# A change to a kernel

A Trainium2 kernel in Tile. Each change is traced through the code before it is run; then its result is given, and at the end why.

## The inputs

From the reference program:

~~~python
D_MODEL = 1024
BATCH = 1
SEQ = 1024
DEPTH = 2
DEC_BATCH = 8
DEC_SEQ = 8
PAST_LEN = 1024
PAGE_SIZE = 128
N_META = 16
N_EVEN = (DEPTH + 1) // 2
N_ODD = DEPTH // 2
D_SSM = D_MODEL // 2
SSM_GROUP = 16
N_SSM_GROUPS = D_SSM // SSM_GROUP
SSM_STATE = 64
HEAD_DIM = 64
N_Q_HEADS = (D_MODEL // 2) // HEAD_DIM
N_KV_HEADS = 2
GQ = N_Q_HEADS // N_KV_HEADS
D_Q = N_Q_HEADS * HEAD_DIM
D_KV = N_KV_HEADS * HEAD_DIM
D_IN_MIX = D_SSM + D_Q + 2 * D_KV
D_OUT_MIX = D_SSM + D_Q
WINDOW = 128
BLOCK = 128
N_BUCKETS = 32
MAX_DISTANCE = 128
CONV_DIM = D_MODEL
CONV_WIDTH = 31
D_FF = 2816
FFN_CONV_WIDTH = 3
EPS = 1e-6
NEG_INF = -1e30
kernel_name = 'hybrid_s5_swa_conformer_decode_step'
_first_inputs = setup_inputs
_narrow_inputs = setup_inputs
~~~

The reference program's inputs, by name, type and shape:

~~~text
x_prompt: float32 [1, 1024, 1024]
x_sample: float32 [8, 8, 1024]
state_ssm_re: float32 [1, 8, 32, 64]
state_ssm_im: float32 [1, 8, 32, 64]
cache_swa_k: float32 [1, 8, 128, 2, 64]
cache_swa_v: float32 [1, 8, 128, 2, 64]
state_conv: float32 [1, 8, 30, 1024]
state_ffn: float32 [2, 8, 2, 2816]
meta_tokens: float32 [16, 1024]
g_mix: float32 [2, 1024]
g_ffn: float32 [2, 1024]
g_final: float32 [1024]
w_in_mix: float32 [1, 1024, 1280]
ssm_lambda_re: float32 [1, 32, 64]
ssm_lambda_im: float32 [1, 32, 64]
ssm_log_step: float32 [1, 32]
ssm_b_re: float32 [1, 32, 64, 16]
ssm_b_im: float32 [1, 32, 64, 16]
ssm_c_re: float32 [1, 32, 16, 64]
ssm_c_im: float32 [1, 32, 16, 64]
ssm_d: float32 [1, 512]
ssm_w_glu: float32 [1, 512, 512]
ssm_b_glu: float32 [1, 512]
rel_bias: float32 [32, 8]
attn_sinks: float32 [1, 8]
w_out_mix: float32 [1, 1024, 1024]
conv_w_pw1: float32 [1, 1024, 2048]
conv_w_dw: float32 [1, 31, 1024]
conv_b_dw: float32 [1, 1024]
conv_ln_g: float32 [1, 1024]
conv_ln_b: float32 [1, 1024]
conv_w_pw2: float32 [1, 1024, 1024]
ffn_w_up: float32 [2, 1024, 5632]
ffn_w_conv: float32 [2, 3, 2816]
ffn_b_conv: float32 [2, 2816]
ffn_w_down: float32 [2, 2816, 1024]
~~~

## The kernel

This version passes the check below. Parts that the changes do not touch are left out, as marked.

~~~python
import math
from contextlib import ExitStack
import numpy as np
import concourse.bass as bass
import concourse.tile as tile
from concourse import mybir
from concourse._compat import with_exitstack
from concourse.masks import make_identity
F32 = mybir.dt.float32
F32R = mybir.dt.float32r
AF = mybir.ActivationFunctionType
OP = mybir.AluOpType
AX = mybir.AxisListType
PSUM = bass.MemoryType.PSUM
DRAM = bass.MemoryType.DRAM
P = 128
# ... lines 17 to 19 left out
NF = DFF // P
# ... lines 21 to 24 left out
HD = 64
# ... lines 26 to 28 left out
NEG = -1e30
INMIX = 1280
NK = 138
NKP = 130
# ... lines 33 to 38 stand in the diff
    def __init__(self, name, n, np_, col0):
# ... lines 40 to 43 left out
        self.col0 = col0
# ... lines 45 to 47 left out
        self.nk = nk
# ... lines 49 to 58 left out
class Pair:
    def __init__(self, a, b):
        self.units = [a, b]
# ... lines 62 to 67 left out
def dap(t, off, dims):
    return bass.AP(tensor=t.tensor, offset=t.offset + off, ap=dims)
class Trunk:
    def __init__(self, ctx, tc, a, o, stop=None, dbg=None):
        self.ctx, self.tc, self.nc = ctx, tc, tc.nc
        self.a, self.o = a, o
        self.A = Stream("A", 528, 528, 0)
# ... lines 75 to 81 stand in the diff
        mk = lambda name, bufs=1, **k: ctx.enter_context(
            tc.tile_pool(name=name, bufs=bufs, reuse_waits="tile", **k))
        self.dram = ctx.enter_context(tc.tile_pool(name="dram", bufs=1, space=DRAM))
        self.psu = ctx.enter_context(tc.tile_pool(name="psu", bufs=3, space=PSUM))
        self.psb = ctx.enter_context(tc.tile_pool(name="psb", bufs=2, space=PSUM))
        self.const = mk("const")
        self.xa = mk("xa")
        self.xb = mk("xb")
# ... lines 90 to 97 stand in the diff
        self.xfD = f("xfD", [P, 2 * 16 * P])
        self.eD = f("eD", [P, 2 * 16 * P])
        self.tD = f("tD", [P, 2 * 16 * 132])
        self.yD = f("yD", [512, 8 * NK])
        self.qD = f("qD", [4, P, 1104])
        self.xbD = f("xbD", [P, KT * 576])
        self.xaD = f("xaD", [P, KT * 528])
        self.bD = f("bD", [8, P, 384])
# ... lines 106 to 111 stand in the diff
    def bank(self, name="bk"):
        return self.psb.tile([P, 512], F32, tag="b", name=name)
    def xtile(self, s, k):
        return (self.xA if s is self.A else self.xB)[:, k, :]
    def actpair(self, kind, k, n, rows=P):
        hi = self.act.tile([P, 576], F32R, tag=f"{kind}{k}h", name=f"{kind}{k}h")
        lo = self.act.tile([P, 576], F32R, tag=f"{kind}{k}l", name=f"{kind}{k}l")
        return hi[:, :n], lo[:, :n]
# ... lines 120 to 130 stand in the diff
    def split(self, src, hi, lo, scale=None, first=None, then=None):
# ... lines 132 to 204 left out
    def mm(self, units):
# ... lines 206 to 214 left out
        nk = units[0].w.nk
        for k in range(nk):
            for u, act, ps in zip(units, acts, out):
# ... lines 218 to 222 left out
                for pi, (wt, xt) in enumerate(((whi, hi), (whi, lo), (wlo, hi))):
                    for ch in range(2):
                        nc.tensor.matmul(ps[:, ch, :c], wt, xt[:, ch * c:(ch + 1) * c],
                                         start=(k == 0 and pi == 0), stop=(k == nk - 1 and pi == 2))
            for u in units if len(units) == 1 else ():
# ... lines 228 to 234 stand in the diff
        for ent in list(self.bg):
            ent[2] += 0.5 * ent[1]
            while ent[2] >= 1:
                ent[2] -= 1
                try:
                    next(ent[0])
                except StopIteration:
                    self.bg.remove(ent)
                    break
    def add_bg(self, gen, rate=1.0):
        self.bg.append([gen, rate, 0.0])
# ... lines 246 to 248 left out
    def rstd(self, ssq, out):
        nc = self.nc
        n = ssq.shape[-1]
        v, y, w, t = (self.small([P, n], nm) for nm in ("v", "y", "w", "t"))
        V = nc.vector
        V.tensor_scalar(v, ssq, 1.0 / D, EPS, op0=OP.mult, op1=OP.add)
        i32 = mybir.dt.int32
        V.tensor_scalar(y.bitcast(i32), v.bitcast(i32), -0.5, 1597463007.0, op0=OP.mult, op1=OP.add)
        for c in (1.0, 0.25, 0.0625):
            V.tensor_tensor(w, y, v, op=OP.mult)
            V.scalar_tensor_tensor(t, y, c, w, op0=OP.mult, op1=OP.mult)
            V.scalar_tensor_tensor(y, t, -3.0, y, op0=OP.add, op1=OP.mult)
        V.tensor_scalar(out, y, -0.125, None, op0=OP.mult)
    def tok_sums(self, s, acc):
        nc = self.nc
        ps = self.psu.tile([P, 2, 512], F32, tag="u", name="psum_s")
# ... lines 265 to 271 left out
        ps = self.psu.tile([P, 2, 512], F32, tag="u", name="psum_r")
# ... lines 273 to 284 left out
        hf = self.t_tile(s.n, "hf")
# ... lines 286 to 299 left out
    def norm(self, s, gcol, kind, st, wait=4):
        for _ in range(wait):
# ... lines 302 to 304 left out
        for _ in range(5):
# ... lines 306 to 314 left out
    def epi_res(self, s, m, st=None):
# ... lines 316 to 325 left out
        self.ident = c.tile([P, P], F32, name="ident", tag="ident")
        self.ones = c.tile([P, P], F32, name="ones", tag="ones")
        self.onesm = c.tile([P, P], F32, name="onesm", tag="onesm")
        self.pt = c.tile([P, 512], F32, name="pt", tag="pt")
        self.hbglu = c.tile([P, 4], F32, name="hbglu", tag="hbglu")
        self.hlng = c.tile([P, 8], F32, name="hlng", tag="hlng")
        self.hlnb = c.tile([P, 8], F32, name="hlnb", tag="hlnb")
# ... lines 333 to 337 left out
    def load_x(self, s):
        nc, a = self.nc, self.a
        xp, xs, meta = a["x_prompt"][0], a["x_sample"].rearrange("b t d -> (b t) d"), a["meta_tokens"]
        kind = "a" if s is self.A else "y"
        self.xrow = []
        for t in range(5):
            for hf in range(2):
                i = 2 * t + hf
                v = self.act.tile([P, 576], F32, tag=f"{kind}{i // 2}{'hl'[i % 2]}", name="xrow")[:, :512]
                cs = slice(512 * hf, 512 * hf + 512)
                if s is self.A and t == 0:
                    nc.sync.dma_start(v[0:NMETA], meta[:, cs])
                    nc.sync.dma_start(v[NMETA:P], xp[0:P - NMETA, cs])
                elif s is self.B and t == 4:
                    nc.sync.dma_start(v[0:64], xp[960:1024, cs])
                    nc.sync.dma_start(v[64:128], xs[:, cs])
                else:
# ... lines 355 to 361 stand in the diff
            self.xA = x
        else:
            self.xB = x
        rows = self.xrow
        ssq = self.const.tile([P, 2, 5], F32, name="ssq" + s.name, tag="ssq" + s.name)
        for t, off in enumerate(s.toks):
            lo = 512 if t == 4 else off
            hi = min(off + P, s.n)
            for hf in range(2):
# ... lines 371 to 388 stand in the diff
        out = self.h0A if s is self.A else self.h0B
        for k in range(KT):
            self.make_h(s, R, self.pc["g_mix"], "a" if s is self.A else "y", k, out)
            yield
    def load_params(self):
        nc, a = self.nc, self.a
        rows = [("g_mix", 16), ("g_ffn", 16), ("g_final", 8), ("ssm_b_glu", 4), ("ssm_d", 4),
# ... lines 396 to 423 stand in the diff
        return self.xb.tile([P, KT, 576], F32, name="xB", tag="xB")
    def spill(self, s):
        t, d = (self.xA, self.xaD) if s is self.A else (self.xB, self.xbD)
# ... lines 427 to 436 left out
    def cmul(self, eng, outr, outi, ar, ai, br, bi, t, u, neg_i=False):
        eng.tensor_tensor(t, ar, br, op=OP.mult)
        eng.tensor_tensor(u, ai, bi, op=OP.mult)
        eng.tensor_tensor(outr, t, u, op=OP.subtract)
        eng.tensor_tensor(t, ar, bi, op=OP.mult)
        eng.tensor_tensor(u, ai, br, op=OP.mult)
        if neg_i:
            self.nc.vector.scalar_tensor_tensor(outi, t, -1.0, u, op0=OP.mult, op1=OP.subtract)
        else:
            eng.tensor_tensor(outi, t, u, op=OP.add)
    def exp_acc(self, out, x, n, r, q):
        V = self.nc.vector
        magic = 12582912.0
        V.tensor_scalar(n, x, 1.0 / math.log(2.0), magic, op0=OP.mult, op1=OP.add)
        V.tensor_scalar(n, n, magic, None, op0=OP.subtract)
        l1 = math.floor(math.log(2.0) * 2 ** 15) / 2 ** 15
# ... lines 453 to 469 stand in the diff
        self.mask16 = pp.tile([P, 16], F32, name="mask16", tag="mask16")
    def prep_loads2(self):
        nc, a, pp = self.nc, self.a, self.prep
        for ri, bn in enumerate(("ssm_b_re", "ssm_b_im")):
            nc.sync.dma_start(self.bt[:, ri], dap(a[bn], 0, [[16, P], [2048, 16], [1, 16]]))
        nc.sync.dma_start(self.mask16, a["c_mask16"])
        self.cns = self.prep.tile([P, 2, 4, P], F32, name="cn", tag="cn")
        for ri, cnm in enumerate(("ssm_c_re", "ssm_c_im")):
# ... lines 478 to 480 left out
        self.h0n = self.prep.tile([P, 2, P], F32, name="h0n", tag="h0n")
        nc.sync.dma_start(self.h0n[:, 0], dap(a["state_ssm_re"], 0, [[P, P], [1, P]]))
        nc.sync.dma_start(self.h0n[:, 1], dap(a["state_ssm_im"], 0, [[P, P], [1, P]]))
    def s5_prep1(self):
        nc = self.nc
# ... lines 486 to 493 stand in the diff
        pl = pp.tile([P, 20, 16], F32, name="pl", tag="pl")
# ... lines 495 to 506 stand in the diff
        for cc in (c1, c2, c3):
            V.scalar_tensor_tensor(th, nn, -cc, th, op0=OP.mult, op1=OP.add)
        lim = 3.1415925
        V.tensor_scalar(th, th, lim, -lim, op0=OP.min, op1=OP.max)
        V.scalar_tensor_tensor(t1, th, -1.0, th, op0=OP.mult, op1=OP.max)
# ... lines 512 to 584 stand in the diff
        def renorm(r, i):
            G.tensor_tensor(q1, r, r, op=OP.mult)
# ... lines 587 to 602 left out
        for _ in range(3):
# ... lines 604 to 606 left out
        w1 = tz[:, 0:256].rearrange("p (a b) -> p a b", a=16)
        w2 = tz[:, 256:512].rearrange("p (a b) -> p a b", a=16)
        ta = pp.tile([P, 2, 16, 16], F32, name="ta", tag="ta")
        tb = pp.tile([P, 2, 16, 9], F32, name="tb", tag="tb")
        for tt, base in ((ta, 0), (tb, 4)):
# ... lines 612 to 615 left out
            while n < tt.shape[3]:
                m = min(n, tt.shape[3] - n)
                bc = lambda ri: e[:, base + lvl, ri, :].unsqueeze(2).to_broadcast([P, 16, m])
                self.cmul(G, tt[:, 0, :, n:n + m], tt[:, 1, :, n:n + m], tt[:, 0, :, 0:m], tt[:, 1, :, 0:m],
# ... lines 620 to 627 stand in the diff
            x1 = self.t_tile(576, "x1").rearrange("p (g m c) -> p g m c", g=4, m=9)
# ... lines 629 to 636 left out
            V.scalar_tensor_tensor(ee[:, 1].rearrange("p g m c -> p (g m c)"),
# ... lines 638 to 644 stand in the diff
                for ri in range(2):
                    nc.tensor.matmul(ps[gi * 32:(gi + 1) * 32, 0:P], bd[:, ri, 4 * j + gi, :],
# ... lines 647 to 653 left out
            for s in range(8):
# ... lines 655 to 672 stand in the diff
                    nc.tensor.transpose(ps[:, gi * P:(gi + 1) * P],
# ... lines 674 to 690 stand in the diff
        sp = self.s5p
        SA = self.area(self.A)
# ... lines 693 to 699 stand in the diff
        m_ = lambda i: SA[:, 1 + i % 2, :512].rearrange("p (g q) -> p g q", g=4)
        x_ = lambda i: SA[:, 3 + i % 2, :4 * NKP].rearrange("p (r g k) -> p r g k", r=2, g=2)
        h_ = lambda i: SA[:, 5 + i % 2, :4 * NK].rearrange("p (r g k) -> p r g k", r=2, g=2)
# ... lines 703 to 709 stand in the diff
            nc.sync.dma_start(SA[:, 1 + i % 2, :512], dap(self.mD, 4 * i * P, [[4096, P], [1, 512]]))
            nc.sync.dma_start(flat3(e_(i)), half(self.eD, i, P))
        def stage1(i):
            u, xf, T, X = u_(i), xf_(i), t_(i), x_(i)
            pr, pi = self.bank("xr"), self.bank("xi")
            for ri, ps in ((0, pr), (1, pi)):
                for gl in range(2):
                    for g2 in range(2):
                        nc.tensor.matmul(ps[g2 * 64:(g2 + 1) * 64, gl * NK:(gl + 1) * NK],
                                         xf[:, ri, gl, g2 * 64:(g2 + 1) * 64], u[:, 2 * gl + g2, :],
                                         start=True, stop=True)
            vr = pr[:, :2 * NK].rearrange("p (g k) -> p g k", g=2)
            vi = pi[:, :2 * NK].rearrange("p (g k) -> p g k", g=2)
            co, si = T[:, 0, :, 1:NKP + 1], T[:, 1, :, 1:NKP + 1]
            t1 = self.t_tile(2 * NKP, "t1").rearrange("p (g k) -> p g k", g=2)
            t2 = self.t_tile(2 * NKP, "t2").rearrange("p (g k) -> p g k", g=2)
            V.tensor_tensor(X[:, 0], vr[:, :, :NKP], co, op=OP.mult)
            V.tensor_tensor(t2, vr[:, :, :NKP], si, op=OP.mult)
            V.tensor_tensor(X[:, 1], vi[:, :, :NKP], co, op=OP.mult)
            V.tensor_tensor(t1, vi[:, :, :NKP], si, op=OP.mult)
            nc.scalar.copy(self.xs[:, 0, 2 * i:2 * i + 2, :], vr[:, :, NKP:NK])
            nc.scalar.copy(self.xs[:, 1, 2 * i:2 * i + 2, :], vi[:, :, NKP:NK])
            V.tensor_tensor(X[:, 1], X[:, 1], t2, op=OP.subtract)
            V.tensor_tensor(X[:, 0], X[:, 0], t1, op=OP.add)
        def stage2(i):
            T, X, H = t_(i), x_(i), h_(i)
# ... lines 736 to 740 left out
            t1 = self.t_tile(2 * NKP, "d1").rearrange("p (g k) -> p g k", g=2)
# ... lines 742 to 748 stand in the diff
            V.tensor_tensor(t1, si, X[:, 1], op=OP.mult)
            V.tensor_tensor(hi, hi, t2, op=OP.add)
# ... lines 751 to 754 left out
        def stage3(i, g2, ys):
            u, m1, E, H = u_(i), m_(i), e_(i), h_(i)
            ps = self.bank("yps")
            hs = slice(64 * g2, 64 * g2 + 64)
            for gl in range(2):
                out = ps[:, gl * NK:(gl + 1) * NK]
                nc.tensor.matmul(out, m1[:, 2 * gl + g2, :], u[:, 2 * gl + g2, :], start=True, stop=False)
                nc.tensor.matmul(out, E[hs, 0, gl, :], H[hs, 0, gl, :], start=False, stop=False)
                nc.tensor.matmul(out, E[hs, 1, gl, :], H[hs, 1, gl, :], start=False, stop=True)
            nc.scalar.copy(ys.rearrange("p (l h) k -> p l h k", h=2)[:, :, g2, :],
# ... lines 765 to 791 stand in the diff
        hs = self.t_tile(256, "hs").rearrange("p (r b g) -> p r b g", r=2, b=8)
        w = self.t_tile(256, "hw").rearrange("p (r b g) -> p r b g", r=2, b=8)
        ab = lambda ri: self.a8[:, ri, :].unsqueeze(1).to_broadcast([P, 8, 16])
        xv = lambda ri: self.xs[:, ri].rearrange("p g b -> p b g")
        h0 = self.h0
        self.cmul(V, hs[:, 0], hs[:, 1], h0[:, 0], h0[:, 1], ab(0), ab(1), w[:, 0], w[:, 1])
        for ri in range(2):
# ... lines 799 to 802 left out
        ps = self.bank("sps")
        for ri in range(2):
# ... lines 805 to 809 left out
        for ri, (ps_, pp_) in enumerate((("ssm_re_s", "ssm_re_p"), ("ssm_im_s", "ssm_im_p"))):
# ... lines 811 to 822 left out
    def attn_setup(self):
# ... lines 824 to 828 left out
        self.nsink = ap.tile([P, 8], F32, name="nsink", tag="nsink")
# ... lines 830 to 836 stand in the diff
        for b in range(4):
            for kv in range(2):
# ... lines 839 to 853 left out
        for b in range(4):
            for kv in range(2):
                nc.sync.dma_start(self.bias_s[32 * b:32 * b + 32, kv, :],
                                  dap(self.bD, 4 * kv * P * 384 + 127, [[P * 384, 4], [383, 8], [1, 136]]))
    def epi_q(self, s, j):
# ... lines 859 to 865 stand in the diff
            self.nc.scalar.copy(self.kT[:, s.col0:s.col0 + s.n].rearrange("p (a b) -> p a b", a=2), ps[:, :, :s.c])
# ... lines 867 to 877 left out
        ps = self.bank("vps")
# ... lines 879 to 895 left out
        V = nc.vector
        mx = self.small([P, 4], "mx")[:nq, :nh]
        V.tensor_reduce(mx, pt, axis=AX.X, op=OP.max)
# ... lines 899 to 902 left out
        sm = self.small([P, 4], "smx")[:nq, :nh]
# ... lines 904 to 907 left out
    def softmax_fin(self, pt, nh, sm, es):
        V = self.nc.vector
        V.tensor_tensor(sm, sm, es, op=OP.add)
        V.reciprocal(sm, sm)
        for h in range(nh):
            V.tensor_scalar(pt[:, h, :], pt[:, h, :], sm[:, h:h + 1], None, op0=OP.mult)
    def attn_blocks(self, tasks, at):
        nc = self.nc
        ap = self.attn2
        V = nc.vector
        todo = [(t, kv) for t in tasks for kv in range(2)]
        qs, live = {}, {}
# ... lines 920 to 926 left out
# ... lines 927 to 944 stand in the diff
                for k, (vt, ko, m) in enumerate(vsegs):
                    ps = self.bank("tps")
                    v = ps.rearrange("p (h k) -> p h k", h=4)[:m, :, :nq]
                    for h in range(4):
                        nc.tensor.transpose(v[:, h, :], d["P"][:, h, ko:ko + m], self.ident[:nq, :nq])
                    t = ap.tile([P, 4, P], F32, name="PT", tag="PT", bufs=2)[:m, :, :nq]
# ... lines 951 to 956 stand in the diff
                q = qs[i // 2]
                pt = ap.tile([P, 4, 256], F32, name="P", tag="P", bufs=2)[:nq, :, :nk]
# ... lines 959 to 970 left out
                sm, es = self.softmax_rows(pt, nq, 4, nk, self.sink[:, sl], self.nsink[:, sl])
                live[i] = {"P": pt, "s": (sm, es)}
# ... lines 973 to 981 stand in the diff
        st["at"] = at
# ... lines 983 to 998 left out
        SB = self.area(self.B)
        at = self.attn2.tile([P, 4, 576], F32, name="at", tag="at")
        st["at"] = at
        vA, vB, vt = self.vA, self.vB, self.vsT
# ... lines 1003 to 1009 left out
        ps = self.bank("kps")
# ... lines 1011 to 1017 left out
        for nm, cch, c0 in (("swa_k_s", "cache_swa_k", P), ("swa_v_s", "cache_swa_v", 2 * P)):
# ... lines 1019 to 1059 left out
            pt = ap.tile([P, 4, 256], F32, name="P", tag="P", bufs=2).rearrange("p a b -> p (a b)")[:, :272]
# ... lines 1061 to 1082 left out
            t = ap.tile([P, 4, P], F32, name="PT", tag="PT", bufs=2)
# ... lines 1084 to 1099 left out
    def epi_u(self, s, j):
        def epi(ps):
            nc = self.nc
            kk = s.n // 8
            us = self.t_tile(s.n, "us").rearrange("p (s k) -> p s k", s=8)
            dst = us.rearrange("p s (a k) -> p a k s", a=2)
            src = ps[:, :, :s.c].rearrange("p a (k s) -> p a k s", s=8)
# ... lines 1107 to 1113 stand in the diff
        def epi(ps):
# ... lines 1115 to 1129 left out
        ys = {}
# ... lines 1131 to 1149 left out
            G = self.t_tile(600, "G")
# ... lines 1151 to 1196 left out
        st = self.fst
# ... lines 1198 to 1201 left out
        for _ in range(8):
            yield
        ps = self.bank("fps")
# ... lines 1205 to 1211 left out
        for _ in range(3):
            yield
        ps = self.bank("fps")
        fs = self.fst
        segs = ((0, 44), (44, 128), (172, 128), (300, 96))
        for i, (c0, n) in enumerate(segs):
            nc.tensor.transpose(ps[:n, i * P:(i + 1) * P], fs[:, c0:c0 + n], self.ident)
        so = self.t_tile(512, "fso")
        for i, (c0, n) in enumerate(segs):
# ... lines 1221 to 1226 left out
        items = []
# ... lines 1228 to 1271 left out
        for _ in range(8):
# ... lines 1273 to 1285 left out
        cs = self.cst
        for _ in range(8):
            yield
        for c0, n, dst in ((0, 120, 0), (120, 120, 120)):
# ... lines 1290 to 1304 left out
    def conv_bg(self, s, st, per=1):
        nc = self.nc
        V = nc.vector
# ... lines 1308 to 1330 left out
        V.tensor_tensor(acc, cv[0], cv[1], op=OP.add)
# ... lines 1332 to 1334 left out
        for _ in range(3):
# ... lines 1336 to 1353 left out
        for _ in range(4):
# ... lines 1355 to 1357 left out
        for _ in range(5):
# ... lines 1359 to 1385 left out
    def final_out(self, s, st, fast=False):
# ... lines 1387 to 1415 left out
    def build(self):
        nc, a, tc = self.nc, self.a, self.tc
        A, B = self.A, self.B
        self.pools()
        self.ctx.enter_context(tc.manual_schedule())
        items = []
        add = items.append
        bg = lambda g, r: (lambda: self.add_bg(g(), r))
        self.h0A, self.h0B = [], []
        win = a["w_in_mix"][0]
        w2 = a["conv_w_pw2"][0]
# ... lines 1427 to 1429 left out
        def start():
            self.s5p = self.right("s5p")
            self.prep = self.right("prep")
# ... lines 1433 to 1452 stand in the diff
            ks = [Unit(self.wblock(win, 0, KT, 1024), h, s, self.epi_k(s)),
                  Unit(self.wblock(win, 0, KT, 1152), h, s, self.epi_v(s))]
# ... lines 1455 to 1461 stand in the diff
            self.attn2 = tc.alloc_tile_pool(name="attn2", bufs=1, reuse_waits="tile")
# ... lines 1463 to 1475 stand in the diff
        nstA, nstB = {}, {}
# ... lines 1477 to 1556 left out
        for _ in self.final_out(B, zB, fast=True):
# ... lines 1558 to 1580 left out
    mask16 = (np.arange(P)[:, None] % 16 == np.arange(16)[None, :]).astype(np.float32)
# ... lines 1582 to 1598 left out
~~~

## The check

Each version is built for the chip and then run in the instruction-level simulator with its race detector on. The run must end, and the outputs must be finite and agree with the reference within bounds. A version can fail by a data race, a semaphore race, a deadlock, NaN or inf, wrong values, a read of memory that it has not written, or a refusal by the build. The simulator fills memory that was never written with NaN and refuses most reads of bytes that still belong to an earlier tile. Tile gives a tile its slot at its first write; tiles of one tag take their slots in the order in which the code first writes them, while other ready work may be reordered; a deadlock over slots is found when the kernel is built. The race detector takes semaphore waits and drains, with what follows from them, as order. Queue order serves between TensorE's matmuls and transposes, except in the row-tile case below; on another engine it does not order a compute instruction's write after an earlier compute instruction's read, whatever the distance. It also counts as data races, when nothing orders them, two engines on one PSUM bank and 32-partition quadrant, reads included; two matmuls from different row tiles of one tiling mode into one bank and quadrant; and two Pool instructions in which different Q7 cores both read or both write the same 16 partitions, the cores being counted from each operand's start partition. A wait on an engine's compute instruction covers its earlier compute instructions. Most reads of SBUF or PSUM bytes last written under another tensor's name are refused, padding included.

## Change 1, to the kernel above

~~~diff
--- before.py
+++ after.py
@@ -33,6 +33,7 @@
 GROUPS = (6, 6, 5, 5)
 NRAW = 4
 NSPL = 5
+NT = 5
 RA = 1.0
 RB = 1.0
 class Stream:
@@ -75,7 +76,7 @@
         self.B = Stream("B", 576, 512, 528)
         self.bg = []
         self.later = []
-        self.now = 0
+        self.now = self.nt = 0
         self.dbg = dbg or {}
     def pools(self):
         tc, ctx = self.tc, self.ctx
@@ -90,8 +91,8 @@
         self.act = mk("act")
         self.wraw = mk("wraw", NRAW)
         self.wsp = mk("wsp", NSPL)
-        self.tr = mk("tr", 5)
-        self.tiny = mk("tiny", 6)
+        self.tr = mk("tr", NT)
+        self.tiny = mk("tiny", 16)
         f = lambda name, shape: self.dram.tile(shape, F32, name=name, tag=name)
         self.uD = f("uD", [P, 32 * NK])
         self.mD = f("mD", [P, 32 * P])
@@ -106,6 +107,9 @@
     def right(self, name, bufs=1):
         return self.tc.alloc_tile_pool(name=name, bufs=bufs, side="right", reuse_waits="tile")
     def t_tile(self, cols=600, name="tt"):
+        while self.later and self.nt - self.later[0][1] > NT - 3:
+            self.tick()
+        self.nt += 1
         return self.tr.tile([P, 600], F32, tag="t", name=name)[:, :cols]
     def small(self, shape, name="sm"):
         return self.tiny.tile(shape, F32, tag="s", name=name, padded_shape=[P, 16])
@@ -120,11 +124,11 @@
     def chain(self, *stages):
         stages[0]()
         if len(stages) > 1:
-            self.later.append((self.now + 1, lambda: self.chain(*stages[1:])))
+            self.later.append((self.now + 1, self.nt, lambda: self.chain(*stages[1:])))
     def tick(self):
         self.now += 1
         while self.later and self.later[0][0] <= self.now:
-            self.later.pop(0)[1]()
+            self.later.pop(0)[2]()
     def flush(self):
         while self.later:
             self.tick()
@@ -228,7 +232,8 @@
                 for i, (k0, n) in enumerate(u.w.cuts):
                     if k == k0 + n - 1:
                         self.split_to(u.w.p0 + i + 1 + NSPL)
-            self.pump()
+            for _ in units:
+                self.pump()
         return out
     def pump(self):
         self.tick()
@@ -355,7 +360,7 @@
                     r0 = s.col0 + s.toks[t] - NMETA
                     nc.sync.dma_start(v, xp[r0:r0 + P, cs])
                 self.xrow.append(v)
-    def take_x(self, s):
+    def take_x(self, s, wait):
         nc = self.nc
         x = self.area(s)[:, :, :s.n]
         if s is self.A:
@@ -371,18 +376,18 @@
                 v = rows[2 * t + hf]
                 junk = self.t_tile(512, "junk")
                 nc.scalar.activation(junk, v, AF.Square, accum_out=ssq[:, hf, t:t + 1])
-                ps = self.bank("xps")
+                ps = self.bank("xps") if s is self.B else self.psu.tile([P, 2, 512], F32, tag="u", name="xps")[:, hf]
                 f = ps.rearrange("p (k m) -> p k m", m=P)
                 for k in range(4):
                     nc.tensor.transpose(f[:, k, :], v[:, k * P:(k + 1) * P], self.ident)
                 (nc.vector.tensor_copy if hf else nc.scalar.copy)(
                     x[:, 4 * hf:4 * hf + 4, lo:hi], f[:, :, lo - off:hi - off])
                 yield
-        sm = self.small([P, 5], "ssum")
-        nc.vector.tensor_tensor(sm, ssq[:, 0], ssq[:, 1], op=OP.add)
-        r = self.small([P, 5], "r0")
-        self.rstd(sm, r)
-        yield
+        r = self.const.tile([P, 5], F32, name="r" + s.name, tag="r" + s.name)
+        nc.vector.tensor_tensor(r, ssq[:, 0], ssq[:, 1], op=OP.add)
+        self.rstd(r, r)
+        for _ in range(wait):
+            yield
         R = self.bcast(s, r, True)
         self.spill(s)
         yield
@@ -396,28 +401,31 @@
                 ("ffn_b_conv", 44), ("conv_b_dw", 8), ("conv_ln_g", 8), ("conv_ln_b", 8),
                 ("ffn_w_conv", 132), ("conv_w_dw", 248)]
         self.pc = {}
-        st = self.t_tile(512, "pst").rearrange("p (t f) -> p t f", t=4)
+        self.tz = self.prep.tile([P, 1152], F32, name="tz", tag="tz")
+        self.pst = self.tz[:, :512].rearrange("p (t f) -> p t f", t=4)
         r = 0
-        for i, (name, n) in enumerate(rows):
+        for name, n in rows:
             self.pc[name] = r
             done = 0
             while done < n:
                 take = min(n - done, P - r % P)
-                nc.gpsimd.dma_start(st[r % P:r % P + take, r // P, :],
+                nc.gpsimd.dma_start(self.pst[r % P:r % P + take, r // P, :],
                                     dap(a[name], done * P, [[P, take], [1, P]]))
                 done += take
                 r += take
-        self.pst, self.npar = st, r
-    def take_params(self):
+        self.npar = r
+    def take_params(self, t0, t1):
         nc = self.nc
         r, pc = self.npar, self.pc
         ps = self.bank("pps")
-        for t in range(4):
+        for t in range(t0, t1):
             n = min(P, r - t * P)
             nc.tensor.transpose(ps[:, t * P:t * P + n], self.pst[:n, t, :], self.ident[:n, :n])
-        nc.vector.tensor_copy(self.pt[:, :r], ps[:, :r])
-        for t, n, w in ((self.hbglu, "ssm_b_glu", 4), (self.hlng, "conv_ln_g", 8), (self.hlnb, "conv_ln_b", 8)):
-            nc.gpsimd.tensor_scalar(t, self.pt[:, pc[n]:pc[n] + w], 0.5, None, op0=OP.mult)
+        r = min(r, t1 * P)
+        nc.vector.tensor_copy(self.pt[:, t0 * P:r], ps[:, t0 * P:r])
+        if t0 == 0:
+            for t, n, w in ((self.hbglu, "ssm_b_glu", 4), (self.hlng, "conv_ln_g", 8), (self.hlnb, "conv_ln_b", 8)):
+                nc.vector.tensor_scalar(t, self.pt[:, pc[n]:pc[n] + w], 0.5, None, op0=OP.mult)
     def area(self, s):
         if s is self.A:
             return self.xa.tile([P, KT, 552], F32, name="xA", tag="xA")
@@ -453,17 +461,19 @@
         V.scalar_tensor_tensor(r, n, -l1, x, op0=OP.mult, op1=OP.add)
         V.scalar_tensor_tensor(r, n, l1 - math.log(2.0), r, op0=OP.mult, op1=OP.add)
         V.tensor_scalar(n, n, 127.0, -126.0, op0=OP.min, op1=OP.max)
+        yield
         V.tensor_scalar(q, r, 1.0 / 5040, None, op0=OP.mult)
         for c in (1 / 720, 1 / 120, 1 / 24, 1 / 6, 0.5, 1.0):
             V.scalar_tensor_tensor(q, q, c, r, op0=OP.add, op1=OP.mult)
+        yield
         bits = n.bitcast(mybir.dt.int32)
         V.tensor_scalar(bits, n, 127.0, 8388608.0, op0=OP.add, op1=OP.mult)
         V.scalar_tensor_tensor(out, q, 1.0, n, op0=OP.add, op1=OP.mult)
     def prep_loads(self):
         nc, a, pp = self.nc, self.a, self.prep
         self.bt = pp.tile([P, 2, 16, 16], F32, name="bt", tag="bt")
-        self.prow = self.t_tile(3 * P + 2, "rows")[:16]
-        rows = self.prow
+        self.prow = pp.tile([P, 2, 4, 9, 16], F32, name="rows", tag="ee").rearrange("p a b c d -> p (a b c d)")[:16]
+        rows = self.prow[:, :3 * P + 2]
         nc.sync.dma_start(rows[:, 3 * P:], dap(a["ssm_log_step"], 0, [[2, 16], [1, 2]]))
         nc.sync.dma_start(rows[:, 0:P], dap(a["ssm_lambda_re"], 0, [[P, 16], [1, P]]))
         nc.sync.dma_start(rows[:, P:2 * P], dap(a["ssm_lambda_im"], 0, [[P, 16], [1, P]]))
@@ -486,8 +496,8 @@
         V, G = nc.vector, nc.gpsimd
         pp = self.prep
         rows = self.prow
-        G.tensor_copy(rows[:, 2 * P:3 * P].rearrange("p (g q) -> p g q", g=2),
-                      rows[:, 3 * P:].unsqueeze(2).to_broadcast([16, 2, 64]))
+        V.tensor_copy(rows[:, 2 * P:3 * P].rearrange("p (g q) -> p g q", g=2),
+                      rows[:, 3 * P:3 * P + 2].unsqueeze(2).to_broadcast([16, 2, 64]))
         ps = self.bank("psp")
         for i in range(3):
             nc.tensor.transpose(ps[:, i * 16:(i + 1) * 16], rows[:, i * P:(i + 1) * P], self.ident[:16, :16])
@@ -495,12 +505,14 @@
         self.pl = pl
         nc.scalar.copy(pl[:, 0:3].rearrange("p a b -> p (a b)"), ps[:, :48])
         lr, li, ls, dt, th, t1, t2, nn, dec, cs, sn, cre, cim, ar, ai, den = (pl[:, i, :] for i in range(16))
-        self.exp_acc(dt, ls, nn, t1, t2)
+        yield
+        yield from self.exp_acc(dt, ls, nn, t1, t2)
         V.tensor_tensor(th, li, dt, op=OP.mult)
         V.tensor_tensor(den, lr, dt, op=OP.mult)
         magic = 12582912.0
         V.tensor_scalar(nn, th, 1.0 / (2 * math.pi), magic, op0=OP.mult, op1=OP.add)
         V.tensor_scalar(nn, nn, magic, None, op0=OP.subtract)
+        yield
         c1 = 6.28125
         c2 = math.floor((2 * math.pi - c1) * 2 ** 21) / 2 ** 21
         c3 = 2 * math.pi - c1 - c2
@@ -512,73 +524,33 @@
         V.tensor_scalar(t1, t1, -1.0, math.pi / 2, op0=OP.mult, op1=OP.add)
         nc.scalar.activation(sn, th, AF.Sin)
         nc.scalar.activation(cs, t1, AF.Sin)
-        self.exp_acc(dec, den, nn, t1, t2)
+        yield
+        yield from self.exp_acc(dec, den, nn, t1, t2)
+        yield
         V.tensor_tensor(den, lr, lr, op=OP.mult)
         V.tensor_tensor(t2, li, li, op=OP.mult)
         V.tensor_tensor(den, den, t2, op=OP.add)
         V.reciprocal(den, den)
         V.tensor_tensor(ar, dec, cs, op=OP.mult)
         V.tensor_tensor(ai, dec, sn, op=OP.mult)
+        yield
         V.tensor_scalar(ar, ar, 1.0, None, op0=OP.subtract)
         V.tensor_tensor(t1, ar, lr, op=OP.mult)
         V.tensor_tensor(t2, ai, li, op=OP.mult)
         V.tensor_tensor(t1, t1, t2, op=OP.add)
         V.tensor_tensor(cre, t1, den, op=OP.mult)
+        yield
         V.tensor_tensor(t1, ai, lr, op=OP.mult)
         V.tensor_tensor(t2, ar, li, op=OP.mult)
         V.tensor_tensor(t1, t1, t2, op=OP.subtract)
         V.tensor_tensor(cim, t1, den, op=OP.mult)
-    def s5_prep(self):
-        nc = self.nc
-        V, G = nc.vector, nc.gpsimd
-        pp, sp = self.prep, self.s5p
-        dec, cs, sn, cre, cim = (self.pl[:, i, :] for i in range(8, 13))
-        bt, cns, h0n, mask16 = self.bt, self.cns, self.h0n, self.mask16
-        tz = pp.tile([P, 1152], F32, name="tz", tag="tz")
-        ap_ = pp.tile([P, 2, 9, 16], F32, name="apw", tag="apw")
-        V.memset(ap_[:, 0, 0, :], 1.0)
-        V.memset(ap_[:, 1, 0, :], 0.0)
-        V.tensor_tensor(ap_[:, 0, 1, :], dec, cs, op=OP.mult)
-        V.tensor_tensor(ap_[:, 1, 1, :], dec, sn, op=OP.mult)
-        tw = pp.tile([P, 4, 16], F32, name="tw", tag="tw")
-        tv = pp.tile([P, 4, 16], F32, name="tv", tag="tv")
-        for m, n in ((1, 1), (2, 2), (4, 4)):
-            bc = lambda ri: ap_[:, ri, m:m + 1, :].to_broadcast([P, n, 16])
-            self.cmul(V, ap_[:, 0, m + 1:m + 1 + n, :], ap_[:, 1, m + 1:m + 1 + n, :],
-                      ap_[:, 0, 1:1 + n, :], ap_[:, 1, 1:1 + n, :], bc(0), bc(1), tw[:, :n], tv[:, :n])
-        apr = pp.tile([P, 2, 8, 16], F32, name="apr", tag="apr")
-        for s in range(8):
-            nc.scalar.copy(apr[:, :, s, :], ap_[:, :, 7 - s, :])
-        self.a8 = sp.tile([P, 2, 16], F32, name="a8", tag="a8")
-        V.tensor_copy(self.a8, ap_[:, :, 8, :])
-        self.r8 = sp.tile([P, 16], F32, name="r8", tag="r8")
-        V.tensor_tensor(self.r8, dec, dec, op=OP.mult)
-        V.tensor_tensor(self.r8, self.r8, self.r8, op=OP.mult)
-        V.tensor_tensor(self.r8, self.r8, self.r8, op=OP.mult)
-        yield
-        bb = pp.tile([P, 2, 16, 16], F32, name="bb", tag="bb")
-        w1 = self.t_tile(256, "w1").rearrange("p (a b) -> p a b", a=16)
-        w2 = self.t_tile(256, "w2").rearrange("p (a b) -> p a b", a=16)
-        cb = lambda c: c.unsqueeze(2).to_broadcast([P, 16, 16])
-        self.cmul(V, bb[:, 0], bb[:, 1], bt[:, 0], bt[:, 1], cb(cre), cb(cim), w1, w2)
-        bd = pp.tile([P, 2, 16, 32], F32, name="bd", tag="bd")
-        G.memset(bd, 0.0)
-        for h in range(2):
-            G.tensor_copy(bd[h * 64:(h + 1) * 64, :, :, h * 16:(h + 1) * 16], bb[h * 64:(h + 1) * 64])
-        ct = pp.tile([P, 2, 16, 16], F32, name="ct", tag="ct")
-        for ri in range(2):
-            ps = self.bank("psc")
-            for t in range(4):
-                nc.tensor.transpose(ps[:, t * P:(t + 1) * P], cns[:, ri, t, :], self.ident)
-            v = ps.rearrange("p (g h c) -> p g h c", g=16, h=2)
-            for h in range(2):
-                nc.scalar.copy(ct[h * 64:(h + 1) * 64, ri], v[h * 64:(h + 1) * 64, :, h, :])
-        ps = self.bank("psh")
-        self.h0 = sp.tile([P, 2, 8, 16], F32, name="h0", tag="h0")
-        for ri in range(2):
-            nc.tensor.transpose(ps[:, ri * P:(ri + 1) * P], h0n[:, ri], self.ident)
-        nc.scalar.copy(self.h0.rearrange("p a b c -> p (a b c)"), ps[:, :256])
-        yield
+        yield
+    def s5_rot(self):
+        nc = self.nc
+        G = nc.gpsimd
+        pp = self.prep
+        cs, sn = self.pl[:, 9, :], self.pl[:, 10, :]
+        tz = self.tz
         e = pp.tile([P, 9, 2, 16], F32, name="e", tag="e")
         q1 = pp.tile([P, 16], F32, name="q1", tag="q1")
         q2 = pp.tile([P, 16], F32, name="q2", tag="q2")
@@ -620,8 +592,72 @@
                           bc(0), bc(1), w1[:, :, :m], w2[:, :, :m])
                 n += m
                 lvl += 1
-        yield
-        dq = lambda t, ri, j, n: dap(t, ri * 16 * n + 4 * j * n, [[32 * n, P], [n, 4], [1, n]])
+        for j in range(4):
+            g4 = slice(4 * j, 4 * j + 4)
+            tt = pp.tile([P, 2, 4, 9, 16], F32, name="tj", tag="tj")
+            t1 = tz[:, 0:576].rearrange("p (g q b) -> p g q b", g=4, q=9)
+            t2 = tz[:, 576:1152].rearrange("p (g q b) -> p g q b", g=4, q=9)
+            f1 = lambda ri: ta[:, ri, g4, :].unsqueeze(2).to_broadcast([P, 4, 9, 16])
+            f2 = lambda ri: tb[:, ri, g4, :].unsqueeze(3).to_broadcast([P, 4, 9, 16])
+            self.cmul(G, tt[:, 0], tt[:, 1], f1(0), f1(1), f2(0), f2(1), t1, t2)
+            for ri in range(2):
+                nc.gpsimd.dma_start(self.dq(self.tD, ri, j, 132),
+                                    tt[:, ri].rearrange("p g q b -> p g (q b)")[:, :, 0:132])
+    def dq(self, t, ri, j, n):
+        return dap(t, ri * 16 * n + 4 * j * n, [[32 * n, P], [n, 4], [1, n]])
+    def s5_prep(self):
+        nc = self.nc
+        V = nc.vector
+        pp, sp = self.prep, self.s5p
+        dec, cs, sn, cre, cim = (self.pl[:, i, :] for i in range(8, 13))
+        bt, cns, h0n, mask16 = self.bt, self.cns, self.h0n, self.mask16
+        ct = pp.tile([P, 2, 16, 16], F32, name="ct", tag="ct")
+        for ri in range(2):
+            ps = self.bank("psc")
+            for t in range(4):
+                nc.tensor.transpose(ps[:, t * P:(t + 1) * P], cns[:, ri, t, :], self.ident)
+            v = ps.rearrange("p (g h c) -> p g h c", g=16, h=2)
+            for h in range(2):
+                nc.scalar.copy(ct[h * 64:(h + 1) * 64, ri], v[h * 64:(h + 1) * 64, :, h, :])
+            yield
+        ap_ = pp.tile([P, 2, 9, 16], F32, name="apw", tag="apw")
+        V.memset(ap_[:, 0, 0, :], 1.0)
+        V.memset(ap_[:, 1, 0, :], 0.0)
+        V.tensor_tensor(ap_[:, 0, 1, :], dec, cs, op=OP.mult)
+        V.tensor_tensor(ap_[:, 1, 1, :], dec, sn, op=OP.mult)
+        tw = pp.tile([P, 4, 16], F32, name="tw", tag="tw")
+        tv = pp.tile([P, 4, 16], F32, name="tv", tag="tv")
+        for m, n in ((1, 1), (2, 2), (4, 4)):
+            bc = lambda ri: ap_[:, ri, m:m + 1, :].to_broadcast([P, n, 16])
+            self.cmul(V, ap_[:, 0, m + 1:m + 1 + n, :], ap_[:, 1, m + 1:m + 1 + n, :],
+                      ap_[:, 0, 1:1 + n, :], ap_[:, 1, 1:1 + n, :], bc(0), bc(1), tw[:, :n], tv[:, :n])
+            yield
+        apr = pp.tile([P, 2, 8, 16], F32, name="apr", tag="apr")
+        for s in range(8):
+            nc.scalar.copy(apr[:, :, s, :], ap_[:, :, 7 - s, :])
+        self.a8 = sp.tile([P, 2, 16], F32, name="a8", tag="a8")
+        nc.scalar.copy(self.a8, ap_[:, :, 8, :])
+        self.r8 = sp.tile([P, 16], F32, name="r8", tag="r8")
+        V.tensor_tensor(self.r8, dec, dec, op=OP.mult)
+        V.tensor_tensor(self.r8, self.r8, self.r8, op=OP.mult)
+        V.tensor_tensor(self.r8, self.r8, self.r8, op=OP.mult)
+        yield
+        bb = pp.tile([P, 2, 16, 16], F32, name="bb", tag="bb")
+        w1 = self.t_tile(256, "w1").rearrange("p (a b) -> p a b", a=16)
+        w2 = self.t_tile(256, "w2").rearrange("p (a b) -> p a b", a=16)
+        cb = lambda c: c.unsqueeze(2).to_broadcast([P, 16, 16])
+        self.cmul(V, bb[:, 0], bb[:, 1], bt[:, 0], bt[:, 1], cb(cre), cb(cim), w1, w2)
+        bd = pp.tile([P, 2, 16, 32], F32, name="bd", tag="bd")
+        V.memset(bd, 0.0)
+        for h in range(2):
+            nc.scalar.copy(bd[h * 64:(h + 1) * 64, :, :, h * 16:(h + 1) * 16], bb[h * 64:(h + 1) * 64])
+        yield
+        ps = self.bank("psh")
+        self.h0 = sp.tile([P, 2, 8, 16], F32, name="h0", tag="h0")
+        for ri in range(2):
+            nc.tensor.transpose(ps[:, ri * P:(ri + 1) * P], h0n[:, ri], self.ident)
+        nc.scalar.copy(self.h0.rearrange("p a b c -> p (a b c)"), ps[:, :256])
+        yield
         for j in range(4):
             g4 = slice(4 * j, 4 * j + 4)
             ee = pp.tile([P, 2, 4, 9, 16], F32, name="ee", tag="ee")
@@ -638,7 +674,19 @@
                                    x1.rearrange("p g m c -> p (g m c)"), -1.0, x2.rearrange("p g m c -> p (g m c)"),
                                    op0=OP.mult, op1=OP.subtract)
             for ri in range(2):
-                nc.sync.dma_start(dq(self.eD, ri, j, P), ee[:, ri, :, 1:9, :].rearrange("p g m c -> p g (m c)"))
+                nc.sync.dma_start(self.dq(self.eD, ri, j, P), ee[:, ri, :, 1:9, :].rearrange("p g m c -> p g (m c)"))
+            yield
+            ff = pp.tile([P, 2, 4, 8, 16], F32, name="ff", tag="cn")
+            y1 = self.t_tile(512, "y1").rearrange("p (g s c) -> p g s c", g=4, s=8)
+            y2 = self.t_tile(512, "y2").rearrange("p (g s c) -> p g s c", g=4, s=8)
+            bc = lambda ri: bb[:, ri, g4, :].unsqueeze(2).to_broadcast([P, 4, 8, 16])
+            ab = lambda ri: apr[:, ri, :, g4].rearrange("p m g -> p g m").unsqueeze(3).to_broadcast([P, 4, 8, 16])
+            V.tensor_tensor(y1, bc(0), ab(0), op=OP.mult)
+            V.tensor_tensor(y2, bc(1), ab(1), op=OP.mult)
+            V.tensor_tensor(ff[:, 0], y1, y2, op=OP.subtract)
+            V.tensor_tensor(y1, bc(0), ab(1), op=OP.mult)
+            V.tensor_tensor(y2, bc(1), ab(0), op=OP.mult)
+            V.tensor_tensor(ff[:, 1], y1, y2, op=OP.add)
             yield
             ps = self.bank("psk")
             for gi in range(4):
@@ -655,18 +703,6 @@
                 nc.sync.dma_start(dap(self.mD, s * 16 * 4096 + 8 * j * P, [[P, 8], [4096, 16], [1, P]]),
                                   z[:, 112 - 16 * s:240 - 16 * s])
             yield
-            ff = pp.tile([P, 2, 4, 8, 16], F32, name="ff", tag="cn")
-            y1 = self.t_tile(512, "y1").rearrange("p (g s c) -> p g s c", g=4, s=8)
-            y2 = self.t_tile(512, "y2").rearrange("p (g s c) -> p g s c", g=4, s=8)
-            bc = lambda ri: bb[:, ri, g4, :].unsqueeze(2).to_broadcast([P, 4, 8, 16])
-            ab = lambda ri: apr[:, ri, :, g4].rearrange("p m g -> p g m").unsqueeze(3).to_broadcast([P, 4, 8, 16])
-            V.tensor_tensor(y1, bc(0), ab(0), op=OP.mult)
-            V.tensor_tensor(y2, bc(1), ab(1), op=OP.mult)
-            V.tensor_tensor(ff[:, 0], y1, y2, op=OP.subtract)
-            V.tensor_tensor(y1, bc(0), ab(1), op=OP.mult)
-            V.tensor_tensor(y2, bc(1), ab(0), op=OP.mult)
-            V.tensor_tensor(ff[:, 1], y1, y2, op=OP.add)
-            yield
             for ri in range(2):
                 ps = self.bank("psf")
                 for gi in range(4):
@@ -674,17 +710,8 @@
                                         ff[:, ri, gi].rearrange("p s c -> p (s c)"), self.ident)
                 xf = self.t_tile(512, "xf")
                 nc.scalar.copy(xf, ps)
-                nc.sync.dma_start(dap(self.xfD, ri * 16 * P + 4 * j * P, [[32 * P, P], [1, 512]]), xf)
-            yield
-            tt = pp.tile([P, 2, 4, 9, 16], F32, name="tj", tag="tj")
-            t1_ = tz[:, 0:576].rearrange("p (g q b) -> p g q b", g=4, q=9)
-            t2_ = tz[:, 576:1152].rearrange("p (g q b) -> p g q b", g=4, q=9)
-            f1 = lambda ri: ta[:, ri, g4, :].unsqueeze(2).to_broadcast([P, 4, 9, 16])
-            f2 = lambda ri: tb[:, ri, g4, :].unsqueeze(3).to_broadcast([P, 4, 9, 16])
-            self.cmul(G, tt[:, 0], tt[:, 1], f1(0), f1(1), f2(0), f2(1), t1_, t2_)
-            for ri in range(2):
-                nc.sync.dma_start(dq(self.tD, ri, j, 132), tt[:, ri].rearrange("p g q b -> p g (q b)")[:, :, 0:132])
-            yield
+                nc.scalar.dma_start(dap(self.xfD, ri * 16 * P + 4 * j * P, [[32 * P, P], [1, 512]]), xf)
+                yield
     def s5_main(self, gA):
         nc = self.nc
         V = nc.vector
@@ -693,7 +720,8 @@
         SB = self.area(self.B)
         self.xs = sp.tile([P, 2, 16, 8], F32, name="xs", tag="xs")
         self.hf = sp.tile([P, 2, 16], F32, name="hf", tag="hfin")
-        u_ = lambda i: SB[:, i % 3, :4 * NK].rearrange("p (g k) -> p g k", g=4)
+        us = lambda i: SA[:, 7, :4 * NK] if i % 4 == 3 else SB[:, i % 4, :4 * NK]
+        u_ = lambda i: us(i).rearrange("p (g k) -> p g k", g=4)
         xf_ = lambda i: SB[:, 3 + i % 2, :512].rearrange("p (r g q) -> p r g q", r=2, g=2)
         t_ = lambda i: SB[:, 5 + i % 2, :528].rearrange("p (r g n) -> p r g n", r=2, g=2)
         e_ = lambda i: (SB[:, 7] if i % 2 else SA[:, 0])[:, :512].rearrange("p (r g q) -> p r g q", r=2, g=2)
@@ -703,7 +731,7 @@
         half = lambda d, i, n: dap(d, 2 * i * n, [[32 * n, P], [16 * n, 2], [1, 2 * n]])
         flat3 = lambda v: v.rearrange("p r g n -> p r (g n)")
         def load1(i):
-            nc.sync.dma_start(SB[:, i % 3, :4 * NK], dap(self.uD, 4 * i * NK, [[32 * NK, P], [1, 4 * NK]]))
+            nc.sync.dma_start(us(i), dap(self.uD, 4 * i * NK, [[32 * NK, P], [1, 4 * NK]]))
             nc.sync.dma_start(flat3(xf_(i)), half(self.xfD, i, P))
             nc.sync.dma_start(flat3(t_(i)), half(self.tD, i, 132))
         def load2(i):
@@ -742,7 +770,7 @@
             t2 = self.t_tile(2 * NKP, "d2").rearrange("p (g k) -> p g k", g=2)
             co, si = T[:, 0, :, 1:NKP + 1], T[:, 1, :, 1:NKP + 1]
             hr, hi = H[:, 0, :, 1:NKP + 1], H[:, 1, :, 1:NKP + 1]
-            nc.gpsimd.memset(H[:, :, :, 0:1], 0.0)
+            V.memset(H[:, :, :, 0:1], 0.0)
             V.tensor_tensor(hr, co, X[:, 0], op=OP.mult)
             V.tensor_tensor(t2, si, X[:, 0], op=OP.mult)
             V.tensor_tensor(hi, co, X[:, 1], op=OP.mult)
@@ -765,27 +793,31 @@
                            ps[:, :2 * NK].rearrange("p (g k) -> p g k", g=2))
             if g2:
                 for t in range(8):
-                    nc.sync.dma_start(dap(self.yD, 4 * i * 16 * 8 * NK + t * NK,
+                    nc.scalar.dma_start(dap(self.yD, 4 * i * 16 * 8 * NK + t * NK,
                                           [[8 * NK, 16], [16 * 8 * NK, 4], [1, NK]]), ys[16 * t:16 * t + 16])
+        self.ydone = 0
         load1(0)
-        yield
+        load2(0)
+        for _ in range(4):
+            yield
         for i in range(10):
-            if i >= 2:
-                ys = SA[:, 7, :4 * NK].rearrange("p (g k) -> p g k", g=4)
-                stage3(i - 2, 0, ys)
-                yield
-                stage3(i - 2, 1, ys)
-                yield
-            if i < 8:
-                stage1(i)
-                yield
             if 1 <= i < 9:
                 stage2(i - 1)
                 yield
             if i + 1 < 8:
                 load1(i + 1)
             if i < 8:
+                stage1(i)
+                yield
+            if i >= 2:
+                ys = self.t_tile(4 * NK, "ys").rearrange("p (g k) -> p g k", g=4)
+                stage3(i - 2, 0, ys)
+                stage3(i - 2, 1, ys)
+                yield
+            if 1 <= i < 8:
                 load2(i)
+            if i >= 2:
+                self.ydone = (i - 1) // 2
             if i in (4, 6, 8):
                 self.s5_gelu(self.A, i // 2 - 2, "a", 0, gA)
                 yield
@@ -830,7 +862,7 @@
         self.sink_s = ap.tile([P, 2], F32, name="sink_s", tag="sink_s")
         self.nsink_s = ap.tile([P, 2], F32, name="nsink_s", tag="nsink_s")
         rel = self.t_tile(392, "rel")
-        nc.gpsimd.memset(rel[32:33, 0:8], NEG)
+        nc.vector.memset(rel[32:33, 0:8], NEG)
         nc.sync.dma_start(rel[0:32, 0:8], a["rel_bias"])
         nc.sync.dma_start(rel[0:33, 8:392], a["c_onehot"])
         nc.sync.dma_start(self.sink, dap(a["attn_sinks"], 0, [[0, P], [1, 8]]))
@@ -859,7 +891,7 @@
         def epi(ps):
             t = self.t_tile(s.n, "qst")
             self.nc.scalar.copy(t.rearrange("p (a b) -> p a b", a=2), ps[:, :, :s.c])
-            self.nc.sync.dma_start(self.qD[j, :, s.col0:s.col0 + s.n], t)
+            self.nc.scalar.dma_start(self.qD[j, :, s.col0:s.col0 + s.n], t)
         return epi
     def epi_k(self, s):
         def epi(ps):
@@ -927,18 +959,8 @@
         for _ in range(4):
             yield
         n = len(todo)
-        for i in range(n + 3):
-            if 0 <= i - 3:
-                (c0, nq, kc0, nk, bcol, vsegs, oc), kv = todo[i - 3]
-                hs = slice(64 * kv, 64 * kv + 64)
-                d = live.pop(i - 3)
-                ps = self.bank("ops")
-                v = ps.rearrange("p (h k) -> p h k", h=4)[hs, :, :nq]
-                for k, (vt, ko, m) in enumerate(vsegs):
-                    nc.tensor.matmul(v, vt[:m, hs], d["PT"][k], start=(k == 0), stop=(k == len(vsegs) - 1))
-                nc.scalar.copy(at[hs, :, oc:oc + nq], v)
-                yield
-            if 0 <= i - 2 < n:
+        for i in range(n + 2):
+            if i >= 2:
                 (c0, nq, kc0, nk, bcol, vsegs, oc), kv = todo[i - 2]
                 d = live[i - 2]
                 d["PT"] = []
@@ -951,6 +973,10 @@
                     nc.scalar.copy(t, v)
                     d["PT"].append(t)
                     yield
+            if 0 <= i - 1 < n:
+                d = live[i - 1]
+                self.softmax_fin(d["P"], 4, *d["s"])
+                yield
             if i < n:
                 (c0, nq, kc0, nk, bcol, vsegs, oc), kv = todo[i]
                 hs = slice(64 * kv, 64 * kv + 64)
@@ -973,9 +999,15 @@
                 if kv == 0:
                     load_q(i // 2 + 1)
                 yield
-            if 0 <= i - 1 < n:
-                d = live[i - 1]
-                self.softmax_fin(d["P"], 4, *d["s"])
+            if i >= 2:
+                (c0, nq, kc0, nk, bcol, vsegs, oc), kv = todo[i - 2]
+                hs = slice(64 * kv, 64 * kv + 64)
+                d = live.pop(i - 2)
+                ps = self.bank("ops")
+                v = ps.rearrange("p (h k) -> p h k", h=4)[hs, :, :nq]
+                for k, (vt, ko, m) in enumerate(vsegs):
+                    nc.tensor.matmul(v, vt[:m, hs], d["PT"][k], start=(k == 0), stop=(k == len(vsegs) - 1))
+                nc.scalar.copy(at[hs, :, oc:oc + nq], v)
                 yield
     def attn_A(self, st):
         at = self.attn2.tile([P, 4, 576], F32, name="at", tag="at")
@@ -1107,7 +1139,7 @@
             for ch in range(2):
                 nc.scalar.copy(dst[:, ch], src[:, ch])
             for t in range(8):
-                nc.sync.dma_start(dap(self.uD, t * 16 * 32 * NK + 8 * j * NK + s.col0 // 8,
+                nc.scalar.dma_start(dap(self.uD, t * 16 * 32 * NK + 8 * j * NK + s.col0 // 8,
                                       [[NK, 8], [32 * NK, 16], [1, kk]]), us[:, t, :])
         return epi
     def epi_glu(self, s, m, g, kind, k0, out):
@@ -1433,20 +1465,24 @@
             self.attn = tc.alloc_tile_pool(name="attn", bufs=1, reuse_waits="tile")
             self.kT = self.attn.tile([P, 1104], F32, name="kT", tag="kT")
             self.prep_loads()
-            self.load_x(A)
             self.constants()
             self.load_params()
+            self.load_x(A)
             self.load_to(NRAW)
             self.prep_loads2()
-            self.s5_prep1()
-            for _ in self.take_x(A):
-                if len(self.h0A) == 0 and not hasattr(self, "ptdone"):
-                    self.ptdone = True
-                    self.take_params()
+            p1 = self.s5_prep1()
+            for i, _ in enumerate(self.take_x(A, 1)):
+                if i == 4:
+                    self.take_params(0, 1)
+                next(p1, None)
                 self.tick()
+            self.take_params(1, 4)
+            for _ in p1:
+                pass
+            self.s5_rot()
             self.load_x(B)
-            self.add_bg(self.take_x(B), 1)
-            self.add_bg(self.s5_prep(), 1)
+            self.add_bg(self.take_x(B, 4), 2)
+            self.add_bg(self.s5_prep(), 1.5)
         add(start)
         def in_units(s, h):
             us = [Unit(self.wblock(win, 0, KT, j * P), h, s, self.epi_u(s, j)) for j in range(4)]
@@ -1455,7 +1491,7 @@
             return us, ks + [Unit(self.wblock_q(j), h, s, self.epi_q(s, j)) for j in range(4)]
         uA, kA = in_units(A, lambda: self.h0A)
         uB, kB = in_units(B, lambda: self.h0B)
-        items += [Pair(uA[0], uA[1])] + uA[2:] + kA
+        items += [Pair(uA[0], uA[1])] + uA[2:] + kA[:2] + uB + kA[2:]
         def close_prep():
             self.drain_bg()
             self.prep.release()
@@ -1463,13 +1499,15 @@
             self.add_bg(self.attn_setup(), 1)
         add(close_prep)
         gA, gB, yaA, yaB = [], [], [], []
-        items += uB[:1]
+        items += kB[:1]
         add(bg(lambda: self.s5_main(gA), 1))
-        items += uB[1:2]
+        items += kB[1:2]
         add(bg(lambda: self.attn_A(atA), 1))
-        items += uB[2:] + kB
+        items += kB[2:]
         def gelu_b():
             for j in range(4):
+                while self.ydone <= j:
+                    yield
                 self.s5_gelu(B, j, "y", 4, gB)
                 yield
         add(bg(gelu_b, 1))
~~~

### Trace

1. Hunks in diff order.
- `NT = 5`, `self.nt`; `tr` stays at 5 buffers and `tiny` goes from 6 to 16.
- `t_tile` drains `later` and counts; `chain` and `tick` use 3-tuples.
- `mm` pumps once per unit, so a Pair pumps twice per k.
- `take_x(s, wait)`: PSUM tag "u" for A, and a const tile `r`+name in place of small tiles.
- `load_params` puts `pst` into `self.tz` (prep); `take_params(t0, t1)`.
- `exp_acc` becomes a generator; `prow` moves to prep tag "ee".
- `s5_prep1` becomes a generator. `s5_rot` is split off on Pool and writes `tD` through a Pool DMA.
- `s5_prep` is reordered, with `bd` on Vector and Scalar; the `xfD` store moves to the Scalar queue.
- `s5_main`: fourth u buffer in SA[7], `ys` in tag "t", new stage order, `ydone`.
- `attn_setup` memset goes to Vector; `epi_q` and `epi_u` stores go to Scalar.
- `attn_blocks` pipeline is shortened by one.
- `start` and the item order change; `gelu_b` waits on `ydone`.

2. `later` tuples. `chain` appends `(now + 1, nt, fn)`, and `tick` tests `[0][0]` and calls `[2]`. The head time is never above `now + 1`, so each `tick()` in `t_tile` pops at least one entry. A re-appended stage carries a fresh `nt`, so the while loop ends.

3. Can a nested tick run a stage that takes a bank while `stage1` holds both "b" banks (`pr, pi`) at `t1 = self.t_tile(...)`? That would block: the third bank waits for readers issued later. It needs three t-tiles taken since the head was queued (`> NT - 3`, i.e. > 2). Every pump begins with `self.tick()`, so an entry survives about one pump of generator steps. A `stage1` step takes two tiles, and the second call sees a difference of only 1 from that step. Another generator in the same pump could add more. Whether any chained stage calls `bank` stands in left-out lines; this stays a small risk.

4. Parameters. Row counts: 16+16+8+4+4 = 48, +44+8+8+8 = 116, +132+248 = 496. Tile 0 covers columns 0 to 127. `take_params(0, 1)` copies `pt[:, 0:128]` and then reads `ssm_b_glu` at 40, `conv_ln_g` at 100 and `conv_ln_b` at 108..116, all inside. The second call has n = 128, 128, 112 and copies 128:496. `ps` is written exactly where it is read. The first call comes at i == 4, and `g_mix` is first needed at `make_h`, after ten tile steps and the bcast. Order holds.

5. `tz` shared by `pst` and the rotation scratch. `s5_rot` is called after `take_params(1, 4)`, so its writes follow the transposes in the program. It is the same tile, so Tile adds the Pool wait on TensorE.

6. `prow` in tag "ee": 2·4·9·16 = 1152 floats, of which 386 are used on 16 partitions. The step columns are now `3 * P:3 * P + 2`, exactly the two loaded. Its last reader is the transpose in `s5_prep1`, fully drained by `for _ in p1: pass` before any `ee` is written. `ff` takes tag "cn" after `ct` has consumed `cns`, because `ct` now stands first in `s5_prep`. `ff` is read by `psf` before the next j writes it.

7. `pl` across yields. Slots 8 to 12 are dec, cs, sn, cre, cim; `s5_rot` takes 9 and 10, which match. `t1` is overwritten by the second `exp_acc` after `activation(cs, t1)`; both are in one tile, so that is tracked. `rstd(r, r)` reads `ssq` into `v` first and writes `out` last. Safe.

8. `xps` in "u" for A: pools use 3·2 + 2 = 8 banks. Each tile is copied in its own step, and only half `hf` is read. During the first Pair two "u" tiles are live. B's generator at rate 2 steps once per pump, so ten tile steps, one rstd step and three more waits put the bcast at pump 15 of 17. It takes the third "u". Even if R stays in PSUM, its last use is step 23, while the tile reusing that slot comes with `kA[0]` at pump 33. Not a deadlock.

9. Is `h0B` full when `uB` starts? Pumps before it: 17 + 4·8 = 49. Steps needed: 10+1+3+1+8 = 23. Yes. `kA[2:]` still reads `h0A`; the "a" tags are next rewritten by `s5_gelu` in `s5_main` and by `attn_A`, both added later.

10. `s5_rot` on Pool: operands are prep tiles in SBUF, no PSUM. The `tj` buffer is single, so the next j's cmul waits for the DMA. The DMA has 132 of 144 columns and no cast. Whether left-out lines inside it name `V`, no longer defined there, is not visible.

11. `s5_main` slots at trip i: stage2(i-1), load1(i+1), stage1(i), stage3(i-2), load2(i).
- Trip 0: u0 is loaded, load1(1) fills SB1, stage1(0). e0 and m0 were loaded beforehand.
- Trip 2: stage2(1) reads t1, then load1(3) writes SA[7], SB[4], SB[6]. xf1 was used in trip 1 and t1 just before. u0, u1, u2 stay in SB0..2. stage3(0) reads u0, h0, e0, m0, then load2(2) reuses e0 and m0.
- Trip 5: load1(6) writes SB2, whose u2 was last read in trip 4; live are u3 (SA7), u4, u5.
- Trip 9: stage3(7) reads SA7, SB7, SA2 and SA6, with nothing overwriting them.
SA[7] is 552 wide, which is 4·138. `ys` left it, so no overlap.

12. `ys` as a t-tile: 552 ≤ 600. Both stage3 calls run without a yield between, each with its own bank. The Scalar DMA reads are tracked for reuse.

13. `ydone = (i-1)//2`: it becomes j+1 at i = 2j+3, where stage3(2j+1) has been issued. `s5_gelu(B, j)` therefore comes after the stores of its 128 channels. Could `gelu_b` spin or meet a missing attribute? `s5_main` is added 40 pumps earlier and stands before it in `bg`, so the attribute exists and a list-order drain finishes it. After 40 pumps `s5_main` has only about 20 steps, and the next items are left out; the printed lines show no use before completion.

14. `attn_blocks`: P(i-2) is transposed before P(i) is allocated, two buffers suffice. PT(i-2) is consumed at the end of the same trip. softmax_fin(i-1) runs before its PT in trip i+1. The last trip n+1 handles n-1. `sm` and `es` are held for less time, and `tiny` has more slots.

15. `bd`: Vector memset, then Scalar copies with [64, 2, 16, 16] patterns, both in SBUF. Moved stores are plain copies, F32 to F32; the Trainium skill's page "DMA: Bandwidth & Descriptors" places casts and accumulation on GpSimd alone and lets a plain DMA go from SP or ACT, so the Scalar queue is legal. Ordering between queues comes from Tile's dependencies on the DRAM tiles.

16. Space: `tiny` grows by 640 bytes; the total cannot be formed.

17. Weighing. No printed line gives a certain fault. The riskiest new access is `load1(3)` writing u into SA[7], closed by `ys` moving to `self.t_tile(4 * NK, "ys")` and by stage3(i-2) reading a slot distinct mod 4. What remains is the nested tick over banks and the item order relative to unseen weight ordering, both unsupported by printed lines. The forecast is that it passes.

Verdict before the run: it passes the check (chance of passing: 75 in 100).

### Result

The version passed the check.

## Why change 1 passed

A near version produced NaN or inf:

~~~text
NonfiniteError: yD_92 has 36864 nan elements, 50%
~~~

From that version to this one:

~~~diff
--- before.py
+++ after.py
@@ -796,4 +796,5 @@
                     nc.scalar.dma_start(dap(self.yD, 4 * i * 16 * 8 * NK + t * NK,
                                           [[8 * NK, 16], [16 * 8 * NK, 4], [1, NK]]), ys[16 * t:16 * t + 16])
+        self.ydone = 0
         load1(0)
         load2(0)
@@ -816,4 +817,6 @@
             if 1 <= i < 8:
                 load2(i)
+            if i >= 2:
+                self.ydone = (i - 1) // 2
             if i in (4, 6, 8):
                 self.s5_gelu(self.A, i // 2 - 2, "a", 0, gA)
@@ -1504,4 +1507,6 @@
         def gelu_b():
             for j in range(4):
+                while self.ydone <= j:
+                    yield
                 self.s5_gelu(B, j, "y", 4, gB)
                 yield
~~~

The weak place is `gelu_b`, which reads `yD` on its own pace while `s5_main` is still issuing the stores. Without the gate, 40 pumps separate the two (one unit of `kB[1:2]`, four of `kB[2:]`, 8 pumps each). At 0.5 step per pump, `s5_main` has then made 20 steps, the end of trip 5. Steps 21, 22 and 23 are stage2(5), stage1(6) and stage3(4), beside `s5_gelu(B, j)` for j = 0, 1, 2. Likely j = 2 then reads channels of which stage3(4) has been issued and stage3(5) has not.

The message fits: 36864 = 64·576 is half of 128·576, one of the two groups of 64 channels over B's 576 columns. A read traced before its writer has no dependency on it, so Tile cannot make it wait.

`while self.ydone <= j: yield` closes this. `ydone` is 1, 2, 3, 4 at trips 3, 5, 7, 9, each set after stage3(2j+1) has issued its stores. The older item order left 72 pumps, 36 steps, before `gelu_b`. The ordering rule comes from the code and from how Tile traces accesses; the message gives only the tensor's name, the NaN count and its share.

On a chip. No chip run of this version is shown, and a pass in the simulator leaves that open.

The trace in hindsight. The forecast was right. Step 13 decided it: it worked out that `ydone` becomes j+1 at i = 2j+3, and counted 40 pumps and about 20 steps, the very gap in which the near version fails. Step 17 ranked `load1(3)` into SA[7] as the riskiest access instead, a place that step 11 had already closed. The result settles the doubts left open in steps 3, 8, 10 and 16: nested ticks, PSUM use by the bcast, left-out lines of `s5_rot`, and space. Step 3 rested on unseen chained stages, step 10 on unseen lines, and step 13 on left-out items after `gelu_b`.

To carry over. When a change reorders work items or alters generator rates, count the steps by which a background reader trails the generator that issues its DRAM stores, and look for a gate that holds the reader until the last needed store has been issued; Tile orders a read only after writes already traced.
